# A change to a kernel

A Trainium2 kernel in Tile for eight cores. Each change is traced through the code before it is run; then its result is given, and at the end why.

## The inputs

From the reference program:

~~~python
D_MODEL = 1024
BATCH = 1
SEQ = 512
DEPTH = 1
SSD_HEADS = 16
SSD_HEAD_DIM = 64
SSD_INNER = SSD_HEADS * SSD_HEAD_DIM
SSD_GROUPS = 2
SSD_STATE = 128
SSD_CONV_DIM = SSD_INNER + 2 * SSD_GROUPS * SSD_STATE
CONV_WIDTH = 4
SSD_CHUNK = 128
ATT_HEADS = 8
ATT_KV_HEADS = 2
ATT_HEAD_DIM = 64
ATT_WIDTH = ATT_HEADS * ATT_HEAD_DIM
IDX_HEADS = 4
IDX_HEAD_DIM = 64
TOPK_MAX = 256
Q_BLOCK = 128
POOL_WINDOWS = (2, 4, 8, 16)
POOL_GROUPS = 4
POOL_GROUP_DIM = 128
POOL_WIDTH = POOL_GROUPS * POOL_GROUP_DIM
N_BRANCH = 3
FFN_HIDDEN = ((8 * D_MODEL // 3 + 255) // 256) * 256
EPS = 1e-6
IN_SIZES = (SSD_INNER, SSD_CONV_DIM, SSD_HEADS, ATT_WIDTH, ATT_KV_HEADS * ATT_HEAD_DIM, ATT_KV_HEADS * ATT_HEAD_DIM, IDX_HEADS * IDX_HEAD_DIM, IDX_HEAD_DIM, IDX_HEADS, POOL_WIDTH, N_BRANCH * D_MODEL)
kernel_name = "hybrid_ssd_dsa_pool_gated_block"
_first_inputs = setup_float32
_narrow_inputs = setup_float32
~~~

The reference program's inputs, by name, type and shape, before any split over the cores:

~~~text
x: bfloat16 [1, 512, 1024]
norm1_w: bfloat16 [1, 1024]
w_in: bfloat16 [1, 1024, 7252]
conv_w: bfloat16 [1, 4, 1536]
conv_b: bfloat16 [1, 1536]
dt_bias: bfloat16 [1, 16]
a_log: bfloat16 [1, 16]
d_skip: bfloat16 [1, 16]
ssd_norm_w: bfloat16 [1, 1024]
pool_w: bfloat16 [1, 4, 128, 128]
pool_scale: bfloat16 [1, 512]
w_up_ssd: bfloat16 [1, 1024, 1024]
w_up_attn: bfloat16 [1, 512, 1024]
w_up_pool: bfloat16 [1, 512, 1024]
w_out: bfloat16 [1, 1024, 1024]
norm2_w: bfloat16 [1, 1024]
w_ffn_in: bfloat16 [1, 1024, 5632]
w_ffn_out: bfloat16 [1, 2816, 1024]
final_norm_w: bfloat16 [1024]
~~~

## The kernel

This version passes the check below. Parts that the changes do not touch are left out, as marked.

~~~python
import concourse.bass as bass
import concourse.tile as tile
from concourse import mybir
F32 = mybir.dt.float32
BF = mybir.dt.bfloat16
ALU = mybir.AluOpType
ACTF = mybir.ActivationFunctionType
AX = mybir.AxisListType
ET = mybir.EngineType
D = 1024
T = 512
EPS = 1e-6
NEG = -1e30
Z0, X0, B0, C0, DT0, Q0, K0, V0, QI0, KI0, WI0, U0, G0 = (
    0, 1024, 2048, 2304, 2560, 2576, 3088, 3216, 3344, 3600, 3664, 3668, 4180)
FH = 2816
FS = FH // 8
MT = ((0, 128), (128, 128), (256, 96))
NB = 10
SEGO = (0, 512, 896, 1152)
def input_shard_spec():
    return {}
def kernel(tc, ins, outs):
# ... lines 24 to 27 left out
    out = outs[0][0]
    mm = nc.tensor.matmul
    vec_, act_, pool_ = nc.vector, nc.scalar, nc.gpsimd
    with (
# ... lines 32 to 34 left out
        tc.sbuf_pool(name="act", bufs=1) as act,
        tc.psum_pool(name="ps", bufs=6) as ps,
        tc.psum_pool(name="pt", bufs=2) as pt,
    ):
        def bank(name, dt=F32, n=512):
            return ps.tile([128, n], dt, name=name, tag="mm")
        def v8(p):
            return p[:].rearrange("p (m q) -> p m q", m=8)
        rG = act.tile([128, 8, 3, 64], BF, name="rG")
        rP = act.tile([128, 8, 64], BF, name="rP")
        rA2 = act.tile([128, 8, 64], BF, name="rA2")
        rE1 = act.tile([128, 3, 8, 64], BF, name="rE1")
        rE2 = act.tile([128, 2, 8, 64], BF, name="rE2")
        with tc.collective(replica_groups=groups, shared_outs=[rG[:], rP[:], rA2[:], rE1[:], rE2[:]], sems=6) as cc:
            sG, sP, sA2, sE1, sKV, sE2 = cc.sems
            def r128(v):
                return v.rearrange("(k p) -> k p", p=128)
            def wsl(c0, n):
                return w_in[:, bass.ds(c0, n)].rearrange("(k p) n -> p k n", p=128)
            chain = []
            def ld(o, i, after=None):
                d = nc.sync.dma_start(out=o, in_=i)
                prev = after if after is not None else (chain[-4] if len(chain) >= 4 else None)
                if prev is not None:
                    tc.add_manual_dep(d.ins, prev.ins.name, mybir.DependencyInfo(mybir.DependencyClass.Sync, mybir.DependencyReason.DATA),
                                      reason="queue depth")
                chain.append(d)
            def wld(name, c0, n, parts=2, after=None):
                t = wts.tile([128, 8, n], BF, name=name)
                src = wsl(c0, n)
                q = 8 // parts
                for i in range(parts):
                    ld(t[:, q * i:q * i + q, :], src[:, q * i:q * i + q, :], after)
                return t
            wqi = wts.tile([128, 8, 324], BF, name="wqi")
            xx = act.tile([128, 4, D], BF, name="xx")
            act_.dma_start(out=xx[:, 0, :], in_=x[0:128, :])
            w1r = cst.tile([8, 128], BF, name="w1r")
            act_.dma_start(out=w1r[:], in_=r128(ins["norm1_w"][0]))
            pid_sp = nc.sync.partition_id()
            pid_g = nc.gpsimd.partition_id()
            ug = pid_sp // 2
            x0 = act.tile([67, D], BF, name="x0")
            nc.sync.dma_start(out=x0[3:67, :], in_=x[bass.ds(pid_sp * 64, 64), :])
            nc.sync.dma_start(out=x0[0:3, :], in_=x[bass.ds((pid_sp + 7) % 8 * 64 + 61, 3), :])
            nc.sync.dma_start(out=xx[:, 1, :], in_=x[128:256, :])
            nc.sync.dma_start(out=wqi[:], in_=wsl(QI0, 324))
            for n in (2, 3):
                nc.sync.dma_start(out=xx[:, n, :], in_=x[128 * n:128 * n + 128, :])
            rows = cst.tile([26, 128], BF, name="rows")
            cw, cb = ins["conv_w"][0], ins["conv_b"]
            for t in range(4):
                nc.sync.dma_start(out=rows[4 + 4 * t:8 + 4 * t, :], in_=cw[:, 1024 + 128 * t:1152 + 128 * t])
            nc.sync.dma_start(out=rows[21:25, :], in_=cb[0, 1024:1536].rearrange("(t c) -> t c", t=4))
            nc.sync.dma_start(out=rows[0:4, :], in_=cw[:, bass.ds(pid_sp * 128, 128)])
            nc.sync.dma_start(out=rows[20:21, :], in_=cb[:, bass.ds(pid_sp * 128, 128)])
            nc.sync.dma_start(out=rows[25:26, :], in_=ins["pool_scale"][:, bass.ds(ug * 128, 128)])
            wBC = wts.tile([128, 8, 512], BF, name="wBC")
            bcs = wsl(B0, 512)
            ld(wBC[:, 0:2, :], bcs[:, 0:2, :])
            h2 = cst.tile([128, 6], BF, name="h2")
            for i, nm in enumerate(("dt_bias", "a_log", "d_skip")):
                nc.sync.dma_start(out=h2[:, 2 * i:2 * i + 2], in_=ins[nm][:, bass.ds(pid_sp * 2, 2)].to_broadcast([128, 2]))
            zrow = cst.tile([128, T], BF, name="zrow")
            vec_.memset(zrow[:], 0.0)
            epsc = cst.tile([128, 1], F32, name="epsc")
            vec_.memset(epsc[:], EPS)
            oneb = cst.tile([128, 128], BF, name="oneb")
            vec_.memset(oneb[:], 1.0)
            onem = cst.tile([128, 128], BF, name="onem")
            vec_.memset(onem[:], 1.0 / D)
            def rsqrt(o, i, tmp):
                act_.activation(out=tmp, in_=i, func=ACTF.Sqrt, bias=epsc[:i.shape[0]])
                vec_.reciprocal(out=o, in_=tmp)
            def warm(n):
                p = pt.tile([128, T], F32, name="warm", tag="tr")
                for _ in range(n):
                    mm(p[:], lhsT=oneb[:], rhs=zrow[:], start=True, stop=True)
            one_f = cst.tile([128, 128], F32, name="one_f")
            pool_.memset(one_f[:], 1.0)
            idf = cst.tile([128, 128], F32, name="idf")
            pool_.affine_select(out=idf[:], in_=one_f[:], compare_op=ALU.is_equal, fill=0.0, base=0,
                                pattern=[[-1, 128]], channel_multiplier=1)
            idb = cst.tile([128, 128], BF, name="idb")
            pool_.tensor_copy(out=idb[:], in_=idf[:])
            tb = cst.tile([128, 2], F32, name="tb")
            act_.activation(out=tb[:, 0:1], in_=epsc[:], func=ACTF.Sqrt)
            ftab = cst.tile([67, 8], F32, name="ftab")
            pool_.memset(ftab[:], 1.0)
            pool_.memset(ftab[0:3, 0:1], 0.0)
            flag = cst.tile([67, 1], F32, name="flag")
            pool_.tensor_copy(out=flag[:], in_=ftab[:, bass.ds(pid_g, 1)])
            dup = cst.tile([128, 128], BF, name="dup")
            for a in range(2):
                dv = dup[64 * a:64 * a + 64, :].rearrange("k (b c l) -> k c b l", b=4, c=2)
                for b in range(2):
                    pool_.tensor_copy(out=dv[:, b], in_=idf[64 * a:64 * a + 64, 64 * a:64 * a + 64].rearrange("k (b l) -> k b l", b=4))
            qibd = act.tile([128, 2, 128], BF, name="qibd")
            pool_.memset(qibd[:], 0.0)
            which = cst.tile([1, 128], F32, name="which")
            pool_.iota(which[:].rearrange("p (b c l) -> p b c l", b=4, c=2), pattern=[[0, 4], [1, 2], [0, 16]], base=1, channel_multiplier=0,
                       allow_small_or_imprecise_dtypes=True)
            band = cst.tile([64, 960], BF, name="band")
            pool_.memset(band[:], 0.0)
            pool_.affine_select(out=band[:], in_=band[:], compare_op=ALU.is_ge, fill=NEG, base=448,
                                pattern=[[-1, 960]], channel_multiplier=1)
            pows = cst.tile([128, NB], F32, name="pows")
            for i in range(NB):
                vec_.memset(pows[:, i:i + 1], 1.0625 * 3.0 ** -(i + 1))
            warm(8)
            vps = pt.tile([128, 64], BF, name="vps", tag="tr")
            nc.tensor.transpose(vps[:, 0:8], w1r[:, :], idb[:8, :8])
            w1 = cst.tile([128, 8], F32, name="w1")
            vec_.tensor_copy(out=w1[:], in_=vps[:, 0:8])
            warm(2)
            ssq = act.tile([128, 5, 2], F32, name="ssq")
            rstd = act.tile([128, 5], F32, name="rstd")
            rms = act.tile([128, 5], F32, name="rms")
            def sq_act(src, n, c):
                jk = act.tile([128, D], BF, name="jk", tag="segd", bufs=2)
                act_.activation(out=jk[:src.shape[0], :src.shape[1]], in_=src, func=ACTF.Square, scale=1.0 / 32.0, accum_out=ssq[:src.shape[0], n, c:c + 1])
            def sq_vec(src, n, c):
                jk = act.tile([128, D], BF, name="jk", tag="segd", bufs=2)
                return vec_.scalar_tensor_tensor(out=jk[:src.shape[0], :src.shape[1]], in0=src, scalar=1.0 / D, in1=src,
                                          op0=ALU.mult, op1=ALU.mult, accum_out=ssq[:src.shape[0], n, c:c + 1])
            sq_act(x0[:, 0:512], 4, 0)
            sq_vec(x0[:, 512:], 4, 1)
            vec_.tensor_tensor(out=ssq[:67, 4, 0:1], in0=ssq[:67, 4, 0:1], in1=ssq[:67, 4, 1:2], op=ALU.add)
            act_.activation(out=rms[:67, 4:5], in_=ssq[:67, 4, 0:1], func=ACTF.Sqrt, bias=epsc[:67])
            sq_act(xx[:, 0, :], 0, 0)
            sq_act(xx[:, 1, :], 1, 0)
            xop = pt.tile([128, 8, 68], BF, name="xop", tag="tr")
            for k in range(8):
                nc.tensor.transpose(xop[:, k, 0:67], x0[:, k * 128:(k + 1) * 128], idb[:67, :67])
            xoT = act.tile([128, 8, 64], BF, name="xoT")
            vec_.reciprocal(out=rstd[:67, 4:5], in_=rms[:67, 4:5])
            x0n = act.tile([67, D], BF, name="x0n", tag="L", bufs=2)
            vec_.tensor_scalar(out=x0n[:], in0=x0[:], scalar1=rstd[:67, 4:5], scalar2=flag[:], op0=ALU.mult, op1=ALU.mult)
            vec_.tensor_copy(out=xoT[:], in_=xop[:, :, 3:67])
            xwp = pt.tile([128, 8, 68], BF, name="xwp", tag="tr")
            for k in range(8):
                nc.tensor.transpose(xwp[:, k, 0:67], x0n[:, k * 128:(k + 1) * 128], idb[:67, :67])
            xw = act.tile([128, 8, 68], BF, name="xw")
            for h in range(2):
                sl = slice(4 * h, 4 * h + 4)
                vec_.tensor_tensor(out=xw[:, sl, 0:67], in0=xwp[:, sl, 0:67], in1=w1[:, sl].unsqueeze(2).to_broadcast([128, 4, 67]), op=ALU.mult)
            xo = xw[:, :, 3:67]
            def rst(a):
                sl = slice(2 * a, 2 * a + 2)
                act_.activation(out=rms[:, sl], in_=ssq[:, sl, 0], func=ACTF.Sqrt, bias=epsc[:])
            def scale(a):
                sl = slice(2 * a, 2 * a + 2)
                vec_.reciprocal(out=rstd[:, sl], in_=rms[:, sl])
                for n in (2 * a, 2 * a + 1):
                    vec_.tensor_scalar(out=xx[:, n, :], in0=xx[:, n, :], scalar1=rstd[:, n:n + 1], scalar2=None, op0=ALU.mult)
            rst(0)
            sq_act(xx[:, 2, :], 2, 0)
            sE1t = act.tile([128, 3, 64], BF, name="sE1t")
            e1 = bank("e1")
            for a in range(2):
                for k in range(8):
                    mm(e1[64 * a:64 * a + 64, 0:64], lhsT=wqi[:, k, 256:320], rhs=xo[:, k, :], start=(k == 0), stop=(k == 7))
            e1c = vec_.tensor_copy(out=sE1t[:, 0, :], in_=e1[:, 0:64])
            cc.remote_dma_broadcast_einops(rE1[:, 0], sE1t[:, 0], remote_sem=sE1, repeat="R P F -> S P R F")
            scale(0)
            for i in range(1, 4):
                ld(wBC[:, 2 * i:2 * i + 2, :], bcs[:, 2 * i:2 * i + 2, :], e1c if i == 1 else None)
            cmr = cst.tile([64, 512], BF, name="cmr")
            pool_.tensor_copy(out=cmr[:], in_=band[:, bass.ds(448 - pid_g * 64, 512)])
            qip = bank("qip")
            for i in range(2):
                for k in range(8):
                    mm(qip[:, i * 64:(i + 1) * 64], lhsT=wqi[:, k, i * 128:(i + 1) * 128], rhs=xo[:, k, :], start=(k == 0), stop=(k == 7))
            for a in range(2):
                for k in range(8):
                    mm(qip[64 * a:64 * a + 64, 128:132], lhsT=xo[:, k, :], rhs=wqi[:, k, 320:324], start=(k == 0), stop=(k == 7))
            x3sq = sq_vec(xx[:, 3, :], 3, 0)
            wi = act.tile([128, 2], F32, name="wi")
            vec_.tensor_copy(out=wi[0:64, :], in_=qip[0:64, 128:132:2])
            vec_.tensor_copy(out=wi[64:128, :], in_=qip[64:128, 129:132:2])
            wx = wld("wx", pid_sp * 128 + X0, 128)
            wkv = wts.tile([128, 8, 386], BF, name="wkv")
# ... lines 217 to 221 left out
            rows2 = cst.tile([24, 128], BF, name="rows2")
            for i, nm in enumerate((ins["norm2_w"][0], ins["final_norm_w"], ins["ssd_norm_w"][0])):
                nc.sync.dma_start(out=rows2[8 * i:8 * i + 8, :], in_=r128(nm))
            wq = wts.tile([128, 8, 512], BF, name="wq", tag="wq")
            for h in range(4):
                ld(wq[:, 2 * h:2 * h + 2, :], wsl(Q0, 512)[:, 2 * h:2 * h + 2, :])
            wz = wld("wz", pid_sp * 128 + Z0, 128)
            pw = wts.tile([128, 128], BF, name="pw")
            nc.sync.dma_start(out=pw[:], in_=ins["pool_w"][0].rearrange("g c d -> (g c) d")[bass.ds(ug * 128, 128), :])
            wg = wld("wg", pid_sp * 384 + G0, 384, 4)
            wpa = wts.tile([128, 8, D], BF, name="wpa")
            for h in range(4):
                ld(wpa[:, h, :], ins["w_up_pool"][0][128 * h:128 * h + 128, :])
            for gg in range(2):
                for h in range(2):
                    ld(wpa[64 * gg:64 * gg + 64, 4 + 2 * h:6 + 2 * h, :],
                       ins["w_up_attn"][0][256 * gg + 128 * h:256 * gg + 128 * h + 128, :].rearrange("(i p) n -> p i n", p=64))
            wup, wua = wpa[:, 0:4], wpa[:, 4:8]
            def wfull(name, src):
                t = wts.tile([128, 8, D], BF, name=name)
                for q in range(8):
                    ld(t[:, q, :], src[128 * q:128 * q + 128, :])
                return t
            wus = wfull("wus", ins["w_up_ssd"][0])
            wo = wfull("wo", ins["w_out"][0])
            wfi = wts.tile([128, 8, 2, FS], BF, name="wfi")
            wfo = wts.tile([128, 3, D], BF, name="wfo", tag="wq")
            def ldfi(q, after=None):
                for ab in (1, 0):
                    ld(wfi[:, 4 * q:4 * q + 4, ab, :],
                       ins["w_ffn_in"][0][512 * q:512 * q + 512, bass.ds(pid_sp * FS + ab * FH, FS)].rearrange("(k p) n -> p k n", p=128), after)
            def ldfo():
                for i, (o, n) in enumerate(MT):
                    ld(wfo[:n, i, :], ins["w_ffn_out"][0][bass.ds(pid_sp * FS + o, n), :])
            ldfi(0)
            ldfi(1)
            ldfo()
            wcp = pt.tile([128, 64], F32, name="wcp", tag="tr")
            mm(wcp[:, 0:1], lhsT=which[0:1, :], rhs=one_f[0:1, 0:1], start=True, stop=True)
            wcol = cst.tile([128, 1], F32, name="wcol")
            act_.copy(out=wcol[:], in_=wcp[:, 0:1])
            vps2 = pt.tile([128, 64], BF, name="vps2", tag="tr")
            nc.tensor.transpose(vps2[:, 0:26], rows[:, :], idb[:26, :26])
            vec = cst.tile([128, 26], F32, name="vec")
            act_.copy(out=vec[:], in_=vps2[:, 0:26])
            pad = act.tile([128, T + 3], BF, name="pad")
            pool_.memset(pad[:, 0:3], 0.0)
            diag = act.tile([128, 20, 128], BF, name="diag")
            for i in (1, 2, 3, 4, 0):
                sl = slice(4 * i, 4 * i + 4)
                pool_.tensor_tensor(out=diag[:, sl, :], in0=idb[:].unsqueeze(1).to_broadcast([128, 4, 128]),
                                    in1=vec[:, sl].unsqueeze(2).to_broadcast([128, 4, 128]), op=ALU.mult)
            qv = qip[:, 0:128].rearrange("p (i q) -> p i q", i=2)
            act_.copy(out=qibd[0:64, :, 0:64], in_=qv[0:64])
            act_.copy(out=qibd[64:128, :, 64:128], in_=qv[64:128])
            rst(1)
            act_.activation(out=tb[:, 1:2], in_=epsc[:], func=ACTF.Silu)
            xT = act.tile([128, 8, T], BF, name="xT", tag="R8")
            xtp = [ps.tile([128, 2, T], BF, name="xtp", tag="mm") for _ in range(4)]
            for n in (0, 1):
                for k in range(8):
                    nc.tensor.transpose(xtp[k // 2][:, k % 2, n * 128:(n + 1) * 128], xx[:, n, k * 128:(k + 1) * 128], idb[:])
            scale(1)
            for b in range(4):
                for k in (2 * b, 2 * b + 1):
                    for n in (2, 3):
                        nc.tensor.transpose(xtp[b][:, k % 2, n * 128:(n + 1) * 128], xx[:, n, k * 128:(k + 1) * 128], idb[:])
            def xev(b):
                for k in (2 * b, 2 * b + 1):
                    if b % 2:
                        act_.activation(out=xT[:, k, :], in_=xtp[b][:, k % 2, :], func=ACTF.Copy, scale=w1[:, k:k + 1])
                    else:
                        vec_.tensor_scalar(out=xT[:, k, :], in0=xtp[b][:, k % 2, :], scalar1=w1[:, k:k + 1], scalar2=None, op0=ALU.mult)
            cmp_ = pt.tile([128, T], F32, name="cmp", tag="tr")
            mm(cmp_[:], lhsT=dup[0:64, :], rhs=cmr[:], start=True, stop=True)
            etp = pt.tile([128, 128], BF, name="etp", tag="tr")
            nc.tensor.transpose(etp[:], dup[:], idb[:])
            cmask = cst.tile([128, 512], BF, name="cmask")
            act_.copy(out=cmask[:], in_=cmp_[:])
            et = cst.tile([128, 128], BF, name="et")
            act_.mul(out=et[:], in_=etp[:], mul=0.5)
            xev(0)
            xev(1)
            xev(3)
            cc.wait_inc(sE1, 16, acquire=[rE1[:, 0]])
            kiT = rE1[:, 0].rearrange("p r f -> p (r f)")
            rs = []
            for i in range(2):
                sp = bank("sp")
                mm(sp[:], lhsT=qibd[:, i, :], rhs=kiT, start=True, stop=True)
                r = act.tile([128, T], BF, name=f"relu{i}")
                vec_.tensor_scalar(out=r[:], in0=sp[:], scalar1=0.0, scalar2=wi[:, i:i + 1], op0=ALU.max, op1=ALU.mult)
                rs.append(r)
            xev(2)
            def proj(w, name, n=128):
                p = bank(name)
                for k in range(8):
                    mm(p[:n, :], lhsT=w(k), rhs=xT[:, k, :], start=(k == 0), stop=(k == 7))
                return p
            sE2t = act.tile([128, 8, 2, 64], BF, name="sE2t")
            def bc(t):
                p = bank("bc")
                for k in range(8):
                    mm(p[:, 0:67], lhsT=wBC[:, k, 128 * t:128 * t + 128], rhs=xw[:, k, 0:67], start=(k == 0), stop=(k == 7))
                bp = act.tile([128, 67], BF, name=f"bp{t}")
                act_.copy(out=bp[:], in_=p[:, 0:67])
                return bp
            def bconv(t, bp):
                p = bank("bcv")
                for j in range(4):
                    mm(p[:, 0:64], lhsT=diag[:, 4 + 4 * t + j, :], rhs=bp[:, j:j + 64], start=(j == 0), stop=(j == 3))
                gsl = slice(4 * (t % 2), 4 * (t % 2) + 4)
                act_.activation(out=sE2t[:, gsl, t // 2, :], in_=p[:, 0:64].unsqueeze(1).to_broadcast([128, 4, 64]), func=ACTF.Silu,
                                bias=vec[:, 21 + t:22 + t])
            c0, c1 = bc(0), bc(1)
            scp = bank("scp")
            for i in range(2):
                mm(scp[:], lhsT=dup[:], rhs=rs[i][:], start=(i == 0), stop=(i == 1))
            score = act.tile([128, T], F32, name="score")
            vec_.tensor_tensor(out=score[:], in0=scp[:], in1=cmask[:], op=ALU.add)
            c2, c3 = bc(2), bc(3)
            amask = act.tile([128, T], BF, name="amask")
            def search():
                mnx = act.tile([128, 4], F32, name="mnx")
                vec_.reduce_max(out=mnx[:, 0:1], in_=score[:], axis=AX.X)
                vec_.tensor_reduce(out=mnx[:, 1:2], in_=scp[:], axis=AX.X, op=ALU.min)
                vec_.tensor_tensor(out=mnx[:, 2:3], in0=mnx[:, 0:1], in1=mnx[:, 1:2], op=ALU.subtract)
                yield
                stp = act.tile([128, NB], F32, name="stp")
                off = act.tile([128, NB], F32, name="off")
                vec_.tensor_scalar(out=stp[:], in0=pows[:], scalar1=mnx[:, 2:3], scalar2=None, op0=ALU.mult)
                vec_.tensor_scalar(out=off[:], in0=stp[:], scalar1=wcol[:], scalar2=None, op0=ALU.mult)
                lo = act.tile([128, NB + 1], F32, name="lo")
                up = act.tile([128, NB + 1], F32, name="up")
                own = act.tile([128, NB + 1], F32, name="own")
                md = act.tile([128, NB + 1], F32, name="md")
                cnt = act.tile([128, NB], F32, name="cnt")
                oth = act.tile([128, NB], F32, name="oth")
                vec_.memset(up[:, 0:1], 0.0)
                vec_.scalar_tensor_tensor(out=lo[:, 0:1], in0=stp[:, 0:1], scalar=-3.0, in1=mnx[:, 0:1], op0=ALU.mult, op1=ALU.add)
                vec_.tensor_tensor(out=md[:, 0:1], in0=lo[:, 0:1], in1=off[:, 0:1], op=ALU.add)
                yield
                ge = act.tile([128, T], BF, name="ge")
                for i in range(NB):
                    vec_.scalar_tensor_tensor(out=ge[:], in0=score[:], scalar=up[:, i:i + 1], in1=md[:, i:i + 1].to_broadcast([128, T]),
# ... lines 367 to 382 left out
            def tick(n):
                for _ in range(2 * n):
                    next(se, None)
            tri = cst.tile([128, 512], BF, name="tri")
# ... lines 387 to 389 left out
            neg = cst.tile([128, 128], BF, name="neg")
# ... lines 391 to 394 left out
            xdt = act.tile([128, 2, 4, 128], BF, name="xdt")
            pool_.memset(xdt[:], 0.0)
            qbd = act.tile([128, 4, 128], BF, name="qbd")
            pool_.memset(qbd[:], 0.0)
            dcol = act.tile([128, 1], F32, name="dcol")
            pool_.tensor_copy(out=dcol[0:64, :], in_=h2[0:64, 4:5])
            pool_.tensor_copy(out=dcol[64:128, :], in_=h2[64:128, 5:6])
            wins = cst.tile([128, 4], F32, name="wins")
            for i in range(4):
                pool_.memset(wins[:, i:i + 1], float(2 << i))
            win = cst.tile([128, 1], F32, name="win")
            pool_.tensor_copy(out=win[:], in_=wins[:, bass.ds(pid_g // 2, 1)])
            dif = cst.tile([128, 144], F32, name="dif")
            pool_.iota(dif[:], pattern=[[1, 144]], base=0, channel_multiplier=-1, allow_small_or_imprecise_dtypes=True)
            inw = cst.tile([128, 144], F32, name="inw")
            pool_.tensor_scalar(out=inw[:], in0=dif[:], scalar1=win[:], scalar2=None, op0=ALU.is_lt)
            pool_.affine_select(out=inw[:], in_=inw[:], compare_op=ALU.is_ge, fill=0.0, base=0,
                                pattern=[[1, 144]], channel_multiplier=-1)
            cnts = cst.tile([128, 2], F32, name="cnts")
            pool_.iota(cnts[:, 0:1], pattern=[[0, 1]], base=1, channel_multiplier=1, allow_small_or_imprecise_dtypes=True)
            pool_.tensor_scalar(out=cnts[:, 0:1], in0=cnts[:, 0:1], scalar1=win[:], scalar2=None, op0=ALU.min)
            pool_.tensor_copy(out=cnts[:, 1:2], in_=win[:])
            pbd = cst.tile([128, 2, 144], BF, name="pbd")
            dcn = cst.tile([128, 128], F32, name="dcn")
# ... lines 419 to 422 left out
            ict = cst.tile([128, 17], F32, name="ict")
            pool_.iota(ict[:, 0:16], pattern=[[1, 16]], base=1, channel_multiplier=0, allow_small_or_imprecise_dtypes=True)
            pool_.tensor_scalar(out=ict[:, 0:16], in0=ict[:, 0:16], scalar1=win[:], scalar2=None, op0=ALU.min)
            pool_.tensor_copy(out=ict[:, 16:17], in_=win[:])
            p = proj(lambda k: wx[:, k, :], "xbc")
            act_.copy(out=pad[:, 3:], in_=p[:])
            for t, bp in enumerate((c0, c1, c2, c3)):
                bconv(t, bp)
            for t in range(2):
                cc.remote_dma_broadcast_einops(rE2[:, t], sE2t[:, :, t, :], remote_sem=sE2, rearrange="R P S F -> S P R F")
            us = act.tile([128, 4, 128], BF, name="us")
            dt = act.tile([128, 4, 2], F32, name="dt")
            vps_ = []
            def du(c):
                vp = bank("vp")
                for k in range(8):
                    mm(vp[:, 0:130], lhsT=xT[:, k, c * 128:(c + 1) * 128], rhs=wkv[:, k, 256:386], start=(k == 0), stop=False)
                mm(vp[:, 0:2], lhsT=idb[:], rhs=h2[:, 0:2], start=False, stop=True)
                vps_.append(vp)
            e2 = bank("e2")
            for t in range(2):
                for k in range(8):
                    mm(e2[:, 64 * t:64 * t + 64], lhsT=wkv[:, k, 128 * t:128 * t + 128], rhs=xo[:, k, :], start=(k == 0), stop=(k == 7))
            act_.copy(out=sE1t[:, 1:3, :], in_=e2[:, 0:128].rearrange("p (t q) -> p t q", t=2))
            for t in (1, 2):
                cc.remote_dma_broadcast_einops(rE1[:, t], sE1t[:, t], remote_sem=sKV, repeat="R P F -> S P R F")
            p = bank("cv")
            for j in range(4):
                mm(p[:], lhsT=diag[:, j, :], rhs=pad[:, j:j + T], start=(j == 0), stop=(j == 3))
            xs = act.tile([128, T], BF, name="xs")
            act_.activation(out=xs[:], in_=p[:], func=ACTF.Silu, bias=vec[:, 20:21])
# ... lines 454 to 458 left out
            ea = act.tile([128, 2], F32, name="ea")
            act_.activation(out=ea[:], in_=h2[:, 2:4], func=ACTF.Exp)
            ah = act.tile([128, 4, 2], BF, name="ah")
            for j in range(2):
                act_.activation(out=ah[:, :, j], in_=dt[:, :, j], func=ACTF.Copy, scale=ea[:, j:j + 1])
            for c in range(4):
                act_.copy(out=us[:, c, :], in_=vps_[c][:, 2:130])
            tp = pt.tile([128, T], BF, name="tpx", tag="tr")
            for c in range(4):
                nc.tensor.transpose(tp[:, c * 128:(c + 1) * 128], xs[:, c * 128:(c + 1) * 128], idb[:])
            vps3 = pt.tile([128, 64], BF, name="vps3", tag="tr")
            nc.tensor.transpose(vps3[:, 0:24], rows2[:, :], idb[:24, :24])
            vec2 = cst.tile([128, 24], F32, name="vec2")
            act_.copy(out=vec2[:], in_=vps3[:, 0:24])
            w2h = act.tile([128, 8], F32, name="w2h")
            pool_.tensor_scalar(out=w2h[:], in0=vec2[:, 0:8], scalar1=0.5, scalar2=None, op0=ALU.mult)
            id2 = cst.tile([128, 128], BF, name="id2")
# ... lines 476 to 481 left out
            for a in range(2):
                for b in range(2):
                    act_.mul(out=qbd[64 * a:64 * a + 64, b:4:2, 64 * a:64 * a + 64],
                             in_=qp[64 * b:64 * b + 64, 128 * a:128 * a + 128].rearrange("p (i q) -> p i q", i=2), mul=0.125)
            acp = bank("acp")
            acv = acp[:, 0:8].rearrange("p (c j) -> p c j", c=4)
            mm(acv, lhsT=tri[:, 0:128], rhs=ah[:], start=True, stop=False)
            for c in range(3):
                mm(acv[:, c + 1:4, :], lhsT=oneb[:], rhs=ah[:, c:c + 1, :].to_broadcast([128, 3 - c, 2]), start=False, stop=False)
            mm(acp[:, 8:16], lhsT=tri[:, 0:128], rhs=ah[:].rearrange("p c j -> p (c j)"), start=False, stop=True)
            nac = act.tile([128, 16], F32, name="nac")
            act_.copy(out=nac[:], in_=acp[:, 0:16])
            nacs, nacl = [nac[:, 8 * i:8 * i + 8].rearrange("p (c j) -> p c j", c=4) for i in range(2)]
            abs_, segs, Ls = [], [], []
            def seg(j):
                ab = bank("ab")
                for c in range(4):
                    mm(ab[:, 128 * c:], lhsT=ah[:, c, j:j + 1].to_broadcast([128, 128]), rhs=tri[:, :T - 128 * c], start=(c == 0), stop=(c == 3))
                abs_.append(ab)
                ad = bank("ad")
                for c in range(4):
                    mm(ad[:, 128 * c:128 * c + 128], lhsT=ah[:, c, j:j + 1].to_broadcast([128, 128]), rhs=tri[:, 0:128], start=(c == 0), stop=False)
                mm(ad[:].rearrange("p (b l) -> p b l", b=4), lhsT=idb[:], rhs=neg[:].unsqueeze(1).to_broadcast([128, 4, 128]), start=False, stop=True)
                segs.append(ad[:].rearrange("p (b l) -> p b l", b=4))
            def decay(j):
                ab, segd = abs_[j], segs[j]
                L = act.tile([128, 1280], BF, name="L", tag="L", bufs=2)
                for b in range(3):
                    o, n = SEGO[b], T - 128 * b
                    act_.activation(out=L[:, o + 128:o + n], in_=ab[:, 128 * b + 128:], func=ACTF.Exp, scale=-1.0, bias=nacs[:, b, j:j + 1])
                for b in range(4):
                    o = SEGO[b]
                    act_.activation(out=L[:, o:o + 128], in_=segd[:, b, :], func=ACTF.Exp, scale=-1.0, bias=nacl[:, b, j:j + 1])
                Ls.append(L)
# ... lines 516 to 524 left out
            BT, CT = [rE2[:, t].rearrange("p r f -> p (r f)") for t in range(2)]
            cbt = act.tile([128, 1280], BF, name="cbt")
            cbps = []
            def cb_(bs):
                p = pt.tile([128, T], F32, name="cbp", tag="tr")
                o, w = 0, []
                for b in bs:
                    n = T - 128 * b
                    mm(p[:, o:o + n], lhsT=BT[:, b * 128:(b + 1) * 128], rhs=CT[:, b * 128:], start=True, stop=True)
                    w.append((cbt[:, SEGO[b]:SEGO[b] + n], p[:, o:o + n]))
                    o += n
                for d, s in w:
                    act_.copy(out=d, in_=s)
            cb_((0,))
            cb_((1, 3))
            decay(1)
            xsT = act.tile([128, T], BF, name="xsT")
            act_.copy(out=xsT[:], in_=tp[:])
            tpv = xsT[:].rearrange("p (c j d) -> p c j d", c=4, j=2)
            for j in range(2):
# ... lines 545 to 548 left out
            sGt = act.tile([128, 8, 3, 64], BF, name="sGt")
            def gatep(b):
                return proj(lambda k: wg[:, k, 128 * b:128 * b + 128], "gp")
            def gatee(b, p):
                act_.activation(out=sGt[:, :, b, :], in_=p[:].rearrange("p (s f) -> p s f", s=8), func=ACTF.Tanh, scale=0.5)
            gp0 = gatep(0)
            tick(5)
            icr = cst.tile([128, 17], F32, name="icr")
            vec_.reciprocal(out=icr[:], in_=ict[:])
            plb = act.tile([128, T], BF, name="plb")
            act_.activation(out=plb[:, 16:], in_=pp[:, 16:], func=ACTF.Copy, scale=icr[:, 16:17])
            th = act.tile([128, T], BF, name="th")
# ... lines 561 to 563 left out
            sz = act.tile([128, T], BF, name="sz")
# ... lines 565 to 567 left out
            att = act.tile([128, 8, T], BF, name="att", tag="xx")
# ... lines 569 to 572 left out
            for i in range(4):
                lp = bank("lp")
                mm(lp[:], lhsT=qbd[:, i, :], rhs=kT, start=True, stop=False)
                mm(lp[:], lhsT=et[:], rhs=amask[:], start=False, stop=True)
                lps.append(lp)
            vtp = pt.tile([128, T], BF, name="vtp", tag="tr")
            for c in range(4):
                nc.tensor.transpose(vtp[:, c * 128:(c + 1) * 128], rE1[:, 2, 2 * c:2 * c + 2].rearrange("p r f -> p (r f)"), idb[:])
            v2 = act.tile([128, 4, 128], BF, name="v2")
            act_.copy(out=v2[:], in_=vtp[:].rearrange("p (c d) -> p c d", c=4))
            yp = bank("yp")
            for j in range(2):
# ... lines 585 to 588 left out
            for i in range(4):
                mx = act.tile([128, 4], F32, name=f"mx{i}")
                vec_.reduce_max(out=mx[:, 0:1], in_=lps[i][:], axis=AX.X, negate=True)
                pr = att[:, i]
                act_.activation(out=pr, in_=lps[i][:], func=ACTF.Exp, bias=mx[:, 0:1], accum_out=mx[:, 1:2])
                mxs.append(mx)
                prs.append(pr)
            sPt = act.tile([128, 8, 64], BF, name="sPt")
            mp = bank("mp")
            mm(mp[:], lhsT=pw[:], rhs=plb[:], start=True, stop=True)
            act_.activation(out=sPt[:], in_=mp[:].rearrange("p (s f) -> p s f", s=8), func=ACTF.Copy, scale=vec[:, 25:26])
            cc.remote_dma_broadcast_einops(rP[:], sPt[:], remote_sem=sP, rearrange="R P S F -> S P R F")
            def prob(i):
                vec_.reciprocal(out=mxs[i][:, 2:3], in_=mxs[i][:, 1:2])
                pn = act.tile([128, T], BF, name=f"pn{i}", tag="pn", bufs=2)
                vec_.tensor_scalar(out=pn[:], in0=prs[i], scalar1=mxs[i][:, 2:3], scalar2=None, op0=ALU.mult)
                tp = pt.tile([128, T], BF, name="tpp", tag="tr")
                for c in range(4):
                    nc.tensor.transpose(tp[:, c * 128:(c + 1) * 128], pn[:, c * 128:(c + 1) * 128], idb[:])
                return tp[:].rearrange("p (c q) -> p c q", c=4)
            gp1 = gatep(1)
# ... lines 610 to 612 left out
            y1 = act.tile([128, T], F32, name="y1")
            vec_.scalar_tensor_tensor(out=y1[:], in0=xs[:], scalar=dcol[:], in1=yp[:], op0=ALU.mult, op1=ALU.add)
            sA2t = act.tile([128, 8, 64], BF, name="sA2t")
            vec_.scalar_tensor_tensor(out=sA2t[:].rearrange("p s f -> p (s f)"), in0=y1[:], scalar=0.5, in1=sz[:], op0=ALU.mult, op1=ALU.mult)
            cc.remote_dma_broadcast_einops(rA2[:], sA2t[:], remote_sem=sA2, rearrange="R P S F -> S P R F")
            gp2 = gatep(2)
            act_.copy(out=pT[:, :, 0, :], in_=tvs[0])
            act_.copy(out=pT[:, :, 1, :], in_=tvs[1])
            gatee(2, gp2)
            cc.remote_dma_broadcast_einops(rG[:].rearrange("p r t f -> p r (t f)"), sGt[:].rearrange("p r t f -> p r (t f)"),
# ... lines 623 to 633 left out
            ya = act.tile([128, 4, 64], BF, name="ya")
            ops = []
            def pv(i):
                op = bank("op")
                for c in range(4):
                    mm(op[:, 0:128], lhsT=v2[:, c, :], rhs=pT[:, c, i, :], start=(c == 0), stop=(c == 3))
                ops.append(op)
            def bq(r):
                return r[:].unsqueeze(1).to_broadcast([128, 8, 64])
            def bm(c0):
                return vec2[:, c0:c0 + 8].unsqueeze(2).to_broadcast([128, 8, 64])
            cc.wait_inc(sA2, 16, acquire=[rA2[:]])
            yw = act.tile([128, 8, 64], BF, name="yw")
            nsq = act.tile([128, 8, 64], BF, name="nsq", tag="sq")
# ... lines 648 to 651 left out
            for i in range(4):
                f = (act_.copy, vec_.tensor_copy)[i % 2]
                f(out=ya[0:64, i, :], in_=ops[i][0:64, 0:64])
                f(out=ya[64:128, i, :], in_=ops[i][64:128, 64:128])
# ... lines 656 to 658 left out
            ry = act.tile([128, 64], F32, name="ry")
            nya = act.tile([128, 64], F32, name="nya")
# ... lines 661 to 663 left out
            m1 = act.tile([128, 8, 64], F32, name="m1")
            m2 = act.tile([128, 8, 64], F32, name="m2", tag="segd", bufs=2)
            m3 = act.tile([128, 8, 64], F32, name="m3")
            g0 = act.tile([128, 8, 64], F32, name="g0", tag="score")
            mg = act.tile([128, 8, 64], BF, name="mg")
# ... lines 669 to 687 left out
            for q in range(2):
                hp = bank("hp")
                hv.append(hp[:, 0:256].rearrange("p (m q) -> p m q", m=4))
                mm(hp[:, 0:256], lhsT=id2[:], rhs=xoT[:, 4 * q:4 * q + 4, :].rearrange("p m q -> p (m q)"), start=True, stop=False)
            hT = act.tile([128, 8, 64], F32, name="hT")
            hw = act.tile([128, 8, 64], BF, name="hw")
        rHt = wts.tile([128, 2, 8, 4, 64], BF, name="rHt", tag="wBC")
        rH = [rHt[:, q] for q in range(2)]
        rR = act.tile([128, 8, 64], F32, name="rR", tag="y1")
        rC = [wts.tile([128, 8, 4, 64], BF, name=f"rC{i}", tag=("wg", "wkv")[i]) for i in range(2)]
        rOb = wts.tile([128, 8, 1024], BF, name="rOb", tag="wpa")
        rO = [rOb[0:64, 4 * q:4 * q + 4].rearrange("p a (b c) -> p (a b) c", b=2) for q in range(2)]
        with tc.collective(replica_groups=groups, shared_outs=[rH[0], rH[1], rR[:], rC[0][:], rC[1][:], rO[0], rO[1]], sems=7) as cc:
# ... lines 701 to 711 left out
            n2q = act.tile([128, 8, 64], BF, name="n2q", tag="sq")
# ... lines 713 to 718 left out
            r2 = act.tile([128, 64], F32, name="r2")
            n2a = act.tile([128, 64], F32, name="n2a")
            rsqrt(r2[:], n2p[:, 0:64], n2a[:])
            cc.remote_dma_broadcast_einops(rR[:], r2[:], remote_sem=sR, repeat="R P F -> S P R F")
            for q in range(2):
                sl = slice(4 * q, 4 * q + 4)
                vec_.tensor_scalar(out=hT[:, sl], in0=hv[q], scalar1=0.5, scalar2=None, op0=ALU.mult)
            warm(6)
            act_.activation(out=tb[:, 1:2], in_=epsc[:], func=ACTF.Silu)
            rRf = rR[:].rearrange("p r f -> p (r f)")
# ... lines 729 to 738 left out
            for i, (o, n) in enumerate(MT):
                bns.append(act.tile([128, T], BF, name=f"bn{i}", tag=f"bn{i}"))
                ans.append(act.tile([128, T], F32, name="an", tag="segd", bufs=2))
                sls.append(act.tile([128, T], BF, name=f"sl{i}", tag="pn", bufs=2))
                acts.append(act.tile([128, T], BF, name=f"ac{i}", tag=f"relu{i}" if i < 2 else "ge"))
            def evb(i):
                o, n = MT[i]
                vec_.tensor_tensor(out=bns[i][:n, :], in0=fb[2 * i + 1][:n, :], in1=rRf[:n, :], op=ALU.mult)
            def eva(i):
                o, n = MT[i]
                vec_.tensor_tensor(out=ans[i][:n, :], in0=fb[2 * i][:n, :], in1=rRf[:n, :], op=ALU.mult)
                act_.activation(out=sls[i][:n, :], in_=ans[i][:n, :], func=ACTF.Silu)
            def prod(i):
                n = MT[i][1]
                vec_.tensor_tensor(out=acts[i][:n, :], in0=sls[i][:n, :], in1=bns[i][:n, :], op=ALU.mult)
# ... lines 754 to 762 left out
            sCb = act.tile([128, 2, 8, 4, 64], BF, name="sCb", tag="R8")
            for q in range(2):
# ... lines 765 to 771 left out
                for m in range(4):
# ... lines 773 to 775 left out
                    else:
                        act_.copy(out=sCt[:, :, m, :], in_=pv)
                cc.remote_dma_broadcast_einops(rC[q][:].rearrange("p r k f -> p r (k f)"), sCt.rearrange("p r k f -> p r (k f)"),
                                               remote_sem=(sC0, sC1)[q], rearrange="R P S F -> S P R F")
            act_.activation(out=tb[:, 1:2], in_=epsc[:], func=ACTF.Sqrt)
            h3 = act.tile([128, 8, 64], F32, name="h3", tag="m1")
            h3w = act.tile([128, 8, 64], BF, name="h3w")
            sq3 = act.tile([128, 8, 64], BF, name="sq3", tag="sq")
            s3p = bank("s3p")
            op = pt.tile([64, D], BF, name="opt", tag="tr")
            for q in range(2):
                cc.wait_inc((sC0, sC1)[q], 16, acquire=[rC[q][:]])
                fp = bank("fp")
                for r in range(8):
                    mm(fp[:, 0:256], lhsT=idb[:], rhs=rC[q][:, r].rearrange("p k f -> p (k f)"), start=(r == 0), stop=(r == 7))
                sl8 = slice(4 * q, 4 * q + 4)
                vec_.tensor_tensor(out=h3[:, sl8, :], in0=fp[:, 0:256].rearrange("p (k f) -> p k f", k=4), in1=hT[:, sl8, :], op=ALU.add)
                act_.activation(out=sq3[:, sl8, :], in_=h3[:, sl8, :], func=ACTF.Square)
                vec_.tensor_tensor(out=h3w[:, sl8, :], in0=h3[:, sl8, :], in1=bm(8)[:, sl8, :], op=ALU.mult)
                if q == 0:
                    warm(6)
                for k in range(4 * q, 4 * q + 4):
                    mm(s3p[:64, 0:1], lhsT=sq3[:, k, :], rhs=onem[:, 0:1], start=(k == 0), stop=(k == 7))
                for m in range(4 * q, 4 * q + 4):
                    nc.tensor.transpose(op[:, m * 128:(m + 1) * 128], h3w[:, m, :], idb[:])
            r3 = act.tile([64, 2], F32, name="r3")
            rsqrt(r3[:, 1:2], s3p[:64, 0:1], r3[:, 0:1])
            sOt = act.tile([64, D], BF, name="sOt")
# ... lines 804 to 808 left out
            for q in range(2):
                cc.wait_inc((sO0, sO1)[q], 16, acquire=[rO[q]])
                nc.sync.dma_start(out=ov[:, :, q, :], in_=rO[q])
~~~

## The check

Each version is built for the chip and then run in the instruction-level simulator with its race detector on. The run must end, and the outputs must be finite and agree with the reference within bounds. A version can fail by a data race, a semaphore race, a deadlock, NaN or inf, wrong values, a read of memory that it has not written, or a refusal by the build. The simulator fills memory that was never written with NaN and refuses most reads of bytes that still belong to an earlier tile. Tile gives a tile its slot at its first write; tiles of one tag take their slots in the order in which the code first writes them, while other ready work may be reordered; a deadlock over slots is found when the kernel is built. The race detector takes semaphore waits and drains, with what follows from them, as order. Queue order serves between TensorE's matmuls and transposes, except in the row-tile case below; on another engine it does not order a compute instruction's write after an earlier compute instruction's read, whatever the distance. It also counts as data races, when nothing orders them, two engines on one PSUM bank and 32-partition quadrant, reads included; two matmuls from different row tiles of one tiling mode into one bank and quadrant; and two Pool instructions in which different Q7 cores both read or both write the same 16 partitions, the cores being counted from each operand's start partition. A wait on an engine's compute instruction covers its earlier compute instructions. Most reads of SBUF or PSUM bytes last written under another tensor's name are refused, padding included.

## Change 1, to the kernel above

~~~diff
--- before.py
+++ after.py
@@ -83,8 +83,6 @@
                 nc.sync.dma_start(out=xx[:, n, :], in_=x[128 * n:128 * n + 128, :])
             rows = cst.tile([26, 128], BF, name="rows")
             cw, cb = ins["conv_w"][0], ins["conv_b"]
-            for t in range(4):
-                nc.sync.dma_start(out=rows[4 + 4 * t:8 + 4 * t, :], in_=cw[:, 1024 + 128 * t:1152 + 128 * t])
             nc.sync.dma_start(out=rows[21:25, :], in_=cb[0, 1024:1536].rearrange("(t c) -> t c", t=4))
             nc.sync.dma_start(out=rows[0:4, :], in_=cw[:, bass.ds(pid_sp * 128, 128)])
             nc.sync.dma_start(out=rows[20:21, :], in_=cb[:, bass.ds(pid_sp * 128, 128)])
@@ -119,6 +117,8 @@
             pool_.tensor_copy(out=idb[:], in_=idf[:])
             tb = cst.tile([128, 2], F32, name="tb")
             act_.activation(out=tb[:, 0:1], in_=epsc[:], func=ACTF.Sqrt)
+            for j in range(4):
+                act_.dma_start(out=rows[4 + 4 * j:8 + 4 * j, :], in_=cw[j, 1024:1536].rearrange("(t c) -> t c", t=4))
             ftab = cst.tile([67, 8], F32, name="ftab")
             pool_.memset(ftab[:], 1.0)
             pool_.memset(ftab[0:3, 0:1], 0.0)
@@ -141,12 +141,7 @@
             pows = cst.tile([128, NB], F32, name="pows")
             for i in range(NB):
                 vec_.memset(pows[:, i:i + 1], 1.0625 * 3.0 ** -(i + 1))
-            warm(8)
-            vps = pt.tile([128, 64], BF, name="vps", tag="tr")
-            nc.tensor.transpose(vps[:, 0:8], w1r[:, :], idb[:8, :8])
-            w1 = cst.tile([128, 8], F32, name="w1")
-            vec_.tensor_copy(out=w1[:], in_=vps[:, 0:8])
-            warm(2)
+            warm(6)
             ssq = act.tile([128, 5, 2], F32, name="ssq")
             rstd = act.tile([128, 5], F32, name="rstd")
             rms = act.tile([128, 5], F32, name="rms")
@@ -166,10 +161,14 @@
             xop = pt.tile([128, 8, 68], BF, name="xop", tag="tr")
             for k in range(8):
                 nc.tensor.transpose(xop[:, k, 0:67], x0[:, k * 128:(k + 1) * 128], idb[:67, :67])
+            vps = pt.tile([128, 64], BF, name="vps", tag="tr")
+            nc.tensor.transpose(vps[:, 0:8], w1r[:, :], idb[:8, :8])
+            w1 = cst.tile([128, 8], F32, name="w1")
             xoT = act.tile([128, 8, 64], BF, name="xoT")
             vec_.reciprocal(out=rstd[:67, 4:5], in_=rms[:67, 4:5])
             x0n = act.tile([67, D], BF, name="x0n", tag="L", bufs=2)
             vec_.tensor_scalar(out=x0n[:], in0=x0[:], scalar1=rstd[:67, 4:5], scalar2=flag[:], op0=ALU.mult, op1=ALU.mult)
+            vec_.tensor_copy(out=w1[:], in_=vps[:, 0:8])
             vec_.tensor_copy(out=xoT[:], in_=xop[:, :, 3:67])
             xwp = pt.tile([128, 8, 68], BF, name="xwp", tag="tr")
             for k in range(8):
@@ -256,6 +255,11 @@
             ldfi(0)
             ldfi(1)
             ldfo()
+            xT = act.tile([128, 8, T], BF, name="xT", tag="R8")
+            xtp = [ps.tile([128, 2, T], BF, name="xtp", tag="mm") for _ in range(4)]
+            for n in (0, 1):
+                for k in range(8):
+                    nc.tensor.transpose(xtp[k // 2][:, k % 2, n * 128:(n + 1) * 128], xx[:, n, k * 128:(k + 1) * 128], idb[:])
             wcp = pt.tile([128, 64], F32, name="wcp", tag="tr")
             mm(wcp[:, 0:1], lhsT=which[0:1, :], rhs=one_f[0:1, 0:1], start=True, stop=True)
             wcol = cst.tile([128, 1], F32, name="wcol")
@@ -276,12 +280,15 @@
             act_.copy(out=qibd[64:128, :, 64:128], in_=qv[64:128])
             rst(1)
             act_.activation(out=tb[:, 1:2], in_=epsc[:], func=ACTF.Silu)
-            xT = act.tile([128, 8, T], BF, name="xT", tag="R8")
-            xtp = [ps.tile([128, 2, T], BF, name="xtp", tag="mm") for _ in range(4)]
-            for n in (0, 1):
-                for k in range(8):
-                    nc.tensor.transpose(xtp[k // 2][:, k % 2, n * 128:(n + 1) * 128], xx[:, n, k * 128:(k + 1) * 128], idb[:])
             scale(1)
+            cmp_ = pt.tile([128, T], F32, name="cmp", tag="tr")
+            mm(cmp_[:], lhsT=dup[0:64, :], rhs=cmr[:], start=True, stop=True)
+            etp = pt.tile([128, 128], BF, name="etp", tag="tr")
+            nc.tensor.transpose(etp[:], dup[:], idb[:])
+            cmask = cst.tile([128, 512], BF, name="cmask")
+            act_.copy(out=cmask[:], in_=cmp_[:])
+            et = cst.tile([128, 128], BF, name="et")
+            act_.mul(out=et[:], in_=etp[:], mul=0.5)
             for b in range(4):
                 for k in (2 * b, 2 * b + 1):
                     for n in (2, 3):
@@ -292,14 +299,6 @@
                         act_.activation(out=xT[:, k, :], in_=xtp[b][:, k % 2, :], func=ACTF.Copy, scale=w1[:, k:k + 1])
                     else:
                         vec_.tensor_scalar(out=xT[:, k, :], in0=xtp[b][:, k % 2, :], scalar1=w1[:, k:k + 1], scalar2=None, op0=ALU.mult)
-            cmp_ = pt.tile([128, T], F32, name="cmp", tag="tr")
-            mm(cmp_[:], lhsT=dup[0:64, :], rhs=cmr[:], start=True, stop=True)
-            etp = pt.tile([128, 128], BF, name="etp", tag="tr")
-            nc.tensor.transpose(etp[:], dup[:], idb[:])
-            cmask = cst.tile([128, 512], BF, name="cmask")
-            act_.copy(out=cmask[:], in_=cmp_[:])
-            et = cst.tile([128, 128], BF, name="et")
-            act_.mul(out=et[:], in_=etp[:], mul=0.5)
             xev(0)
             xev(1)
             xev(3)
@@ -329,7 +328,7 @@
             def bconv(t, bp):
                 p = bank("bcv")
                 for j in range(4):
-                    mm(p[:, 0:64], lhsT=diag[:, 4 + 4 * t + j, :], rhs=bp[:, j:j + 64], start=(j == 0), stop=(j == 3))
+                    mm(p[:, 0:64], lhsT=diag[:, 4 + 4 * j + t, :], rhs=bp[:, j:j + 64], start=(j == 0), stop=(j == 3))
                 gsl = slice(4 * (t % 2), 4 * (t % 2) + 4)
                 act_.activation(out=sE2t[:, gsl, t // 2, :], in_=p[:, 0:64].unsqueeze(1).to_broadcast([128, 4, 64]), func=ACTF.Silu,
                                 bias=vec[:, 21 + t:22 + t])
~~~

### Trace

1. Hunks in order.
 - H1 removes four sync DMAs into `rows[4 + 4 * t:8 + 4 * t]`.
 - H2 adds four ACT DMAs into `rows[4 + 4 * j:8 + 4 * j]`.
 - H3 cuts `warm(8)` to `warm(6)`, drops `warm(2)`, and removes the `vps`/`w1` block.
 - H4 puts `vps`, its transpose and the `w1` copy back after the `xop` transposes (pool `pt`, tag "tr", 2 slots).
 - H5 and H6 move `xT`, the `xtp` tiles (pool `ps`, 6 slots) and the n=0,1 transposes ahead of `wcp`.
 - H6 and H7 move `cmp_`, `etp`, `cmask`, `et` ahead of the n=2,3 transposes.
 - H8 changes the diag index from `4 + 4 * t + j` to `4 + 4 * j + t`.

2. Does the new load match the new index? Before, row 4+4t+j held tap j of channel block t. Now the source `cw[j, 1024:1536]` splits into 4 rows of 128, so row 4+4j+t holds tap j, channels 1024+128t onward.
 - j=0,t=0: row 4, diag 4.
 - j=1,t=2: row 10, diag 10, channels 1280..1407 of tap 1.
 - j=3,t=3: row 19, diag 19.
 `bconv` multiplies diag 4+4j+t by `bp[:, j:j + 64]`, the same tap as before. The printed `cv` convolution uses diag 0..3, filled from `rows[0:4]`, unchanged. Values agree.

3. Is every row of `rows` written before its transpose? The rows are 0-3, 4-19 (new), 20, 21-24 and 25: 26 in all. The destinations are disjoint, so the two issuing queues do not conflict. `nc.tensor.transpose(vps2[:, 0:26], rows[:, :], idb[:26, :26])` stands after all of them, and Tile makes it wait on the DMA semaphores. A plain BF to BF copy from ACT is legal HWDGE. Both sides are [4,128].

4. Does `bconv(0)` now read diag groups not yet made? It reads diag 4, 8, 12 and 16, in groups 1 to 4. The Pool loop `for i in (1, 2, 3, 4, 0)` writes all five before the first `bconv` in code order, so the dependencies cover all four matmuls.

5. Is `w1` read before its new write? Its first printed reader is the `xw` tensor_tensor, after `vec_.tensor_copy(out=w1[:], in_=vps[:, 0:8])`; `xev` is later still. `x0n` uses `rstd` and `flag` only. Both w1 accesses there are on VectorE with a tracked RAW dependency.

6. Slots of "tr": warm takes A, xop takes B, and vps takes A once the six warm matmuls are done. xwp needs A (freed by the w1 copy) or B (freed by the xoT copy). Could that be a cycle? The w1 copy needs the vps transpose, which precedes xwp on TensorE, and x0n needs no xwp. The order is PE xop, vps; VectorE x0n, w1, xoT; PE xwp, so nothing waits backwards.

7. Does vps in A right after warm make a row-tile conflict? Warm contracts 128 rows in the full array; vps has K=8. The fault counted concerns different row tiles of one tiling mode, and these are not two row tiles of one mode. TensorE matmuls complete in program order by the Trainium skill's page "TensorE: Matmul & The Clock Gate". Nobody reads warm. No accumulation group is open in A, so its bits do not matter.

8. Slots of "mm": e1, qip, then four xtp make six. A BF [128,2,512] tile is 2048 bytes, one bank each. qip is still read by the qibd copies, but its bank is its own. The first `sp` takes e1's slot, freed by `e1c`; the second can take qip's after the qibd copies. First-write order within the tag is unchanged.

9. Are the early n=0,1 transposes reading scaled data? `scale(0)` stands above them and writes xx[:,0] and xx[:,1]. The n=2,3 ones still follow `scale(1)`. `xev` reads an xtp bank only after both pairs. Transposes overwrite their own columns, so cleared bits lose nothing.

10. cmp_ and etp: the tag order stays wcp, vps2, cmp, etp. cmp takes wcp's slot after the wcol copy, etp vps2's after the vec copy; both copies precede on ACT. `cmr` and `dup` are written earlier by Pool. ACT then reaches `cmask` after rst(1), which needs only the squares. No cycle; wcp to cmp, K=1 to K=64, has the ACT read between.

11. Lines 217-221 are left out; their order against the moved code does not change. `xT` first gets its R8 slot in `xev`, as before.

12. No fault was found. The riskiest new access is `diag[:, 4 + 4 * j + t, :]`, closed by the matching load from `cw[j, 1024:1536]`; next is vps behind warm, closed by step 7. The forecast is a pass.

Verdict before the run: it passes the check (chance of passing: 91 in 100).

### Result

The version passed the check.

## Why change 1 passed

A near version read memory that it had not written, or went out of bounds:

~~~text
concourse.bass_interp.WorkerFailure: Worker process crashed during simulation: 1 (exit code 1), 2 (exit code 1), 3 (exit code 1), 4 (exit code 1), 5 (exit code 1), 6 (exit code 1), 7 (exit code 1), 8 (exit code 1)
Worker 1 raised ValueError: rows_135: access pattern [[512, 4], [1, 512]] at element offset 512, with 2-byte elements, spans bytes [0, 1024) of each partition, counted from the tensor's first byte there, but the tensor's bytes there are [0, 256). On trn2 a run past the end does not wrap into the next partition: it lands on whatever is allocated after the tensor in the same one. Keep the access inside the tensor, or allocate one tensor that covers the whole range
[cut]
~~~

From that version to this one:

~~~diff
--- before.py
+++ after.py
@@ -84,5 +84,4 @@
             rows = cst.tile([26, 128], BF, name="rows")
             cw, cb = ins["conv_w"][0], ins["conv_b"]
-            nc.sync.dma_start(out=rows[4:20, :].rearrange("(j t) c -> j t c", j=4), in_=cw[:, 1024:1536].rearrange("j (t c) -> j t c", t=4))
             nc.sync.dma_start(out=rows[21:25, :], in_=cb[0, 1024:1536].rearrange("(t c) -> t c", t=4))
             nc.sync.dma_start(out=rows[0:4, :], in_=cw[:, bass.ds(pid_sp * 128, 128)])
@@ -119,4 +118,6 @@
             tb = cst.tile([128, 2], F32, name="tb")
             act_.activation(out=tb[:, 0:1], in_=epsc[:], func=ACTF.Sqrt)
+            for j in range(4):
+                act_.dma_start(out=rows[4 + 4 * j:8 + 4 * j, :], in_=cw[j, 1024:1536].rearrange("(t c) -> t c", t=4))
             ftab = cst.tile([67, 8], F32, name="ftab")
             pool_.memset(ftab[:], 1.0)
~~~

The riskiest place is the new load of `rows` together with the changed index in `bconv`. The load `act_.dma_start(out=rows[4 + 4 * j:8 + 4 * j, :], in_=cw[j, 1024:1536].rearrange("(t c) -> t c", t=4))` writes four whole rows per DMA. Its SBUF side has one partition dimension of 4 and a run of 128 elements, 256 bytes, inside the tensor's row. It puts tap j, block t in row 4+4j+t, which is what `diag[:, 4 + 4 * j + t, :]` reads.

The near version used one DMA with `rows[4:20, :].rearrange("(j t) c -> j t c", j=4)`. There dim 0 steps four rows (512 elements) and the t dimension steps one row inside it. The message shows `[[512, 4], [1, 512]]`: t and c merged into a run of 512 elements, 1024 bytes, against the tensor's 256 bytes per partition. By the message and the Trainium skill's SBUF and DMA pages, only dim 0 selects partitions, and a run past the row's end does not wrap into the next one. The split into four DMAs removes exactly that. The rearrange that remains is on the DRAM side, where it is harmless.

The moved `vps` copy still precedes the `xw` multiply, the first printed reader of `w1`.

The trace in hindsight. The forecast was right. Steps 2 to 4 decided it: rows, taps and diag indices match (row 10 is tap 1, block 2), and all 26 rows are written. Step 3 checked shape [4,128] but never asked about partition steps or the 256-byte row, the point on which the near version fell; its conclusion holds.

Step 8's count stands: e1, qip and the four `xtp` tiles fill the six slots, and e1's slot is free once `e1c` has read it. Step 11 rests on left-out lines. The pass settles the doubts about "tr" and "mm" slot cycles in steps 6, 8 and 10 for the build; the version's behaviour on a chip was not run.

To carry over. When a DMA into several SBUF partitions is regrouped, check that dim 0 of the SBUF side alone steps partitions and that each run stays within the tensor's bytes per partition; then check that the row order matches every index that reads it.
